# A change to a kernel

A Trainium2 kernel in raw Bass. Each change is traced through the code before it is run; then its result is given, and at the end why.

## The inputs

From the reference program:

~~~python
D_MODEL = 1024
BATCH = 1
SEQ = 256
DEPTH = 1
HEAD_DIM = 64
N_HEADS = 4
BRANCH_W = N_HEADS * HEAD_DIM
N_BRANCH = 4
Q_BLOCK = 128
CMP_BLOCK = 32
SEL_BLOCK = 64
SEL_TOPK = 16
NSA_WINDOW = 512
SWA_WINDOW = 128
SWA_KV_HEADS = 2
RET_CHUNK = 128
RMS_EPS = 1e-6
LN_EPS = 1e-5
NEG_INF = -1e30
TINY = 1e-30
FORCED_SCORE = 1e4
IN_WIDTHS = (
    BRANCH_W, 6 * HEAD_DIM, 3 * N_HEADS, BRANCH_W,
    BRANCH_W, SWA_KV_HEADS * HEAD_DIM, SWA_KV_HEADS * HEAD_DIM, BRANCH_W,
    BRANCH_W, BRANCH_W, BRANCH_W, BRANCH_W,
    BRANCH_W, BRANCH_W, BRANCH_W, BRANCH_W,
)
IN_W = sum(IN_WIDTHS)
IN_OFFSETS = tuple(int(v) for v in np.cumsum(IN_WIDTHS)[:-1])
DEPTH_2 = 2
N_A_LAYERS = DEPTH_2 // 2
N_B_LAYERS = DEPTH_2 - N_A_LAYERS
CONV_WIDTH = 31
DIFF_HEADS = 8
DIFF_HEAD_DIM = 64
DIFF_V_DIM = 2 * DIFF_HEAD_DIM
ROT_DIM = DIFF_HEAD_DIM // 4
ROPE_THETA = 500000.0
MEM_TOKENS = 256
MEM_HEADS = 4
MEM_HEAD_DIM = D_MODEL // MEM_HEADS
SUBLN_EPS = 1e-5
def setup_inputs(seed=0):
    out = dict(first_inputs(seed))
    for name, value in second_inputs(seed + 1).items():
        if name != "x":
            out[name + "_2"] = value
    return out
def setup_inputs(seed=0):
    import zlib
    import numpy as np
    out = dict(_drawn_inputs(seed))
    spreads = {}
    factors = {'b_ada': 3.063,
     'norm_g': 3.098,
     'cmp_pos': 8.0,
     'sink': 8.0,
     'norm_mix_2': 3.468,
     'norm_mem_2': 8.0,
     'norm_ffn_2': 3.117,
     'norm_final_2': 2.963,
     'conv_b_pw1_2': 5.93,
     'conv_ln_g_2': 2.907,
     'conv_ln_b_2': 5.5,
     'conv_b_pw2_2': 3.209,
     'kv_norm_2': 4.857,
     'diff_lambda_k1_2': 4.685,
     'diff_lambda_k2_2': 5.248,
     'diff_subln_g_2': 6.195}
    for name, (base, spread) in spreads.items():
        noise = np.random.default_rng([zlib.crc32(name.encode()), seed]).standard_normal(out[name].shape)
        drawn = base * np.exp(spread * noise) if base else spread * noise
        out[name] = jnp.asarray(drawn.astype(out[name].dtype))
    for name, factor in factors.items():
        out[name] = (out[name] * factor).astype(out[name].dtype)
    return out
~~~

## The kernel

This version passes the check below. Parts that the changes do not touch are left out, as marked.

~~~python
from contextlib import ExitStack
import numpy as np
import concourse.bass as bass
from concourse import mybir
F32 = mybir.dt.float32
F32R = mybir.dt.float32r
I32 = mybir.dt.int32
ALU = mybir.AluOpType
ACT = mybir.ActivationFunctionType
AX = mybir.AxisListType
P = 128
D = 1024
S = 256
NT = S // P
KT = D // P
HD = 64
# ... lines 17 to 20 left out
TAPS = 31
# ... lines 22 to 29 left out
HIGH_ROOM, LOW_ROOM = 8, 16
HIGH_AT = {"turned": 8, "still": 0, "apart": 0}
LOW_AT = {"turned": 16, "still": 8, "apart": 4}
RMS_EPS, LN_EPS = 1e-6, 1e-5
# ... lines 34 to 39 stand in the diff
           "q": ("norm_mix_2", 1, KT), "mem1": ("norm_mem_2", 1, KT), "ffn1": ("norm_ffn_2", 1, KT)}
N_VECTOR_ROWS = sum(n for *_, n in VECTORS.values())
W_A_Q, W_A_KV, W_A_G, W_A_Z = 0, 256, 640, 652
W_B_Q, W_B_K, W_B_V, W_B_Z = 908, 1164, 1292, 1420
W_C_Q, W_C_K, W_C_V, W_C_Z = 1676, 1932, 2188, 2444
W_D_Q, W_D_K, W_D_V, W_D_Z = 2700, 2956, 3212, 3468
COMMON = {"ident": (0, 128), "ones": (128, 128), "causal": (256, 256), "invfreq": (512, 8), "half": (520, 8)}
COMMON_W = 528
FIRST = {"alibi": (0, 1024), "window": (1024, 1024), "decay": (2048, 1024), "strict": (3072, 384),
         "after": (3456, 128), "cmp_bias": (3584, 64), "cmp_mask": (3648, 64), "block": (3712, 256)}
FIRST_W = 3968
def constants():
# ... lines 52 to 60 left out
    first = np.zeros((P, FIRST_W), np.float32)
    k, i = np.arange(P)[:, None], np.arange(2 * P)[None, :]
    gamma = 1.0 - 2.0 ** (-5.0 - np.arange(NH))
    for h in range(NH):
        bias = -slopes[h] * rel
# ... lines 66 to 84 left out
    at = [(ada.shape[1] // 3 * i + q * S, S) for i in (1, 0)]
    return [(pieces, nk, ("first", q, f)) for f, (pieces, nk, _) in zip(range(0, KT, CK), chunks(ada, KT, at))]
def gate_modulation(ada, n):
    return [(pieces, nk, ("gate", n, f)) for f, (pieces, nk, _) in zip(range(0, KT, CK), chunks(ada, KT, [(2 * D + n * CN, CN)]))]
# ... lines 89 to 94 stand in the diff
        for cols in blocks:
            plan.extend(chunks(m, tiles, cols, kind))
    def square(m):
        for f in range(0, KT, CK):
# ... lines 99 to 105 left out
    add(w_in, [(W_C_Q, 512)], kind="still")
    add(w_in, [(W_C_V, 512)])
    gate = [chunk for n in range(2) for chunk in gate_modulation(ada, n)]
    add(w_in, [(W_B_Q, 384)], kind="still")
    add(w_in, [(W_B_V, 384)], [(W_A_KV + 3 * HD, HD), (W_A_KV + 5 * HD, HD + 3 * NH + BW)])
    add(w_in, [(W_A_Q, BW + 3 * HD), (W_A_KV + 4 * HD, HD)], kind="still")
    for i in ORDER:
        gates, branches = ([[(m, tiles, c)] for c in range(0, D, CN)] for m, tiles in ((w["w_merge"][0, i], KT), (w["w_br"][0, i], BW // P)))
        for group in ([gates[0] + gates[1], branches[0] + branches[1]] if i == ORDER[-1] else [gates[0] + branches[0], gates[1] + branches[1]]):
            for m, tiles, c in group:
                add(m, [(c, CN)], tiles=tiles)
            if gate:
                plan.append(gate.pop(0))
    add(w["mem_w_k_2"][0], [(0, CN)], kind="still")
    square(w["w_out"][0])
    add(w["mem_w_k_2"][0], [(CN, CN)], kind="still")
# ... lines 122 to 128 stand in the diff
        even(w["mem_w_v_2"][layer])
    def memory_use(layer):
        even(w["mem_w_q_2"][layer], kind="still")
# ... lines 132 to 166 left out
        self.k, self.name, self.eng = k, name, eng
        self.n, self.met, self.last, self.chunk, self.logs, self.between, self.round = 0, {}, None, 0, False, None, 0
    def tells(self, sem, *events):
        self.n += 1
        self.last = At(self.name, self.n, sem, self.k.counted(sem, 1))
        self.mark(*events)
        return self.k.sem(sem), 1
# ... lines 174 to 178 left out
    def wait_ge(self, *events):
        if self.k.dry:
            return
        for e in events:
            at = self.k.told[e] if isinstance(e, (str, tuple)) else e
            if at is not None and self.met.get(at.line, 0) < at.n:
                self.eng.wait_ge(self.k.sem(at.sem), at.value)
                self.met[at.line] = at.n
class Ring:
    def __init__(self, name, tensors):
        self.name, self.tensors, self.at, self.keys = name, tensors, {}, []
    def take(self, key):
        if key not in self.at:
            self.at[key] = len(self.keys)
            self.keys.append(key)
        return self.of(key)
    def of(self, key):
        return self.tensors[self.at.get(key, 0) % len(self.tensors)]
    def free(self, key):
        return ("free", self.name, key)
    def before(self, key):
        i = self.at.get(key, 0) - len(self.tensors)
        return self.free(self.keys[i]) if i >= 0 else None
class Operand:
    def __init__(self, name, parts, before=None):
# ... lines 204 to 209 left out
    def free(self, chunk):
        return ("taken", self.before, chunk) if self.before else None
class Kernel:
    N_RAW, N_SPLIT = 4, 3
    def __init__(self, nc, ctx, w, out):
        self.nc, self.ctx, self.w, self.out = nc, ctx, w, out
        self.told, self.sems, self.dry = {}, {}, True
# ... lines 217 to 222 left out
        self.at = self.base
# ... lines 224 to 229 left out
    def sb(self, name, shape, dt=F32, at=None):
        n = -(-4 * int(np.prod(shape[1:])) // 32) * 32
        if at is None:
            at, self.at = self.at, self.at + n
            assert self.at <= self.limit, (name, self.at)
        return self.nc.alloc_sbuf_tensor_at(name, list(shape), dt, offset=at)
# ... lines 236 to 241 left out
    def ring(self, name, n, shape):
        return Ring(name, [self.sb(f"{name}{i}", shape) for i in range(n)])
# ... lines 244 to 255 left out
    def counted(self, sem, by):
        self.counts[sem] = self.counts.get(sem, 0) + by
# ... lines 258 to 302 left out
        self.ident, self.ones, self.causal, self.invfreq, self.half = (
            self.common[:, at:at + n] for at, n in (COMMON[name] for name in ("ident", "ones", "causal", "invfreq", "half")))
        self.room(432)
        self.vector_rows = self.sb("vector_rows", [N_VECTOR_ROWS, P])
        at, self.vcol = 0, {}
# ... lines 308 to 315 left out
        self.product = Ring("product", [bank(f"product{i}") for i in range(4)])
        self.small = Ring("small", [bank(f"small{i}") for i in range(4)])
        common_end = self.at
        self.layout_condition()
        self.at = self.after_gate
# ... lines 321 to 323 left out
        self.at = common_end
# ... lines 325 to 331 left out
        self.gate = self.sb("gate", [P, D])
# ... lines 333 to 336 left out
    def layout_branches(self):
# ... lines 338 to 351 left out
        self.z = {b: self.sb("z_" + b, two) for b in "cd"}
        self.z["b"] = self.z["d"]
        self.merged = self.sb("merged", [P, NT, D])
# ... lines 355 to 357 left out
        self.y_ring = self.ring("y", 2, two)
# ... lines 359 to 361 left out
        self.part, self.sink, self.gates_z = self.v_c[:, 0, :], self.sb("sink_row", [P, NH]), self.sb("gates_z_a", [P, NT, 3 * NH + BW])
        self.gates, self.z["a"] = self.gates_z[:, :, 0:3 * NH], self.gates_z[:, :, 3 * NH:]
    def layout_second(self):
        self.junk = self.sb("junk", [P, CN])
        after_junk = self.at
# ... lines 367 to 377 stand in the diff
        self.diff_rings = self.ring("drows", 4, [P, 512]), self.ring("dturned", 2, [P, 512])
        self.at = after_kv
        self.memory_rings = self.ring("mrows", 3, [P, 512]), self.ring("mturned", 2, [P, 512])
        self.q_mem = self.sb("q_mem", [P, KT, S])
# ... lines 382 to 384 left out
        self.at = after_junk
# ... lines 386 to 388 left out
        self.mids = self.ring("mid", 2, [P, CK, S])
        self.up_sums = [self.sb(f"up_sums{b}", [P, 2, S]) for b in range(2)]
        self.ffn_diagonal, self.ffn_roots = self.sb("ffn_diagonal", [P, NT, P]), self.sb("ffn_roots", [P, S])
        self.positions, self.lambda_rows = self.sb("positions", [P, NT], I32), self.sb("lambda_rows", [P, 4, HD])
def weave(tasks, fill=(), limit=3, ahead=False):
# ... lines 394 to 406 left out
    drain(fill)
def interleave(lane, queues, fill, spread=False, ahead=False):
# ... lines 409 to 426 left out
    while more or any(tasks or active for tasks, _, active in queues):
# ... lines 428 to 432 left out
        else:
            drain(row)
# ... lines 435 to 438 left out
        drain(row)
def drain(gen):
    for _ in gen:
        pass
# ... lines 443 to 454 left out
def act_split(k, n):
    if n < len(k.split):
        i, j = k.split[n], n % k.N_SPLIT
        k.act.wait_ge(("weights", i), ("multiplied", n - k.N_SPLIT) if n >= k.N_SPLIT else None)
        k.act.eng.activation(parts_of(k, i, j)[0], raw_of(k, i), ACT.Copy).then_inc(
            *k.act.tells("weights_high", ("weights high", i)))
def vec_split(k, n, gate=True):
# ... lines 462 to 468 left out
def vec_modulation(k, name, n, first):
    V, i = k.vec, k.whole_weights[name, n, first]
    raw, total = raw_of(k, i), modulation_sums(k, name, n)
    V.wait_ge("c silu", ("weights", i), "gate bias" if name == "gate" else None)
# ... lines 473 to 491 left out
def pe_block(k, key, x, tiles, items, order=None, inside={}, early={}):
# ... lines 493 to 500 left out
    for step, (first, part) in enumerate(order):
# ... lines 502 to 530 left out
def pe_apart(k, key, ring, x):
# ... lines 532 to 534 left out
    for step, first in enumerate(range(0, KT, CK)):
# ... lines 536 to 539 left out
        for b in range(CK):
            bank, column = ring.of((key, b)), slice(b * P, (b + 1) * P)
            if step == 0:
                pe.wait_ge(ring.before((key, b)))
# ... lines 544 to 552 left out
def pe_columns(k, key, x, tiles, inside={}, early={}):
    return pe_block(k, key, x, tiles, tokens(), None, inside, early)
def pe_square(k, key, x, inside={}):
# ... lines 556 to 558 left out
    bank = k.small.take(key)
# ... lines 560 to 563 left out
def turned_views(k, key, x, tile0, t, n=CK):
    at = slice(tile0, tile0 + n)
    hi, lo = (v[:, at, t * P:(t + 1) * P] for v in (x.high, x.low))
    return hi, lo, k.small.of(key)[:, 0:P * n].rearrange("p (k n) -> p k n", n=P)
def act_turn(k, key, x, tile0, t, n=CK, scale=1.0):
    hi, _, ps = turned_views(k, key, x, tile0, t, n)
    k.act.wait_ge(x.free(tile0 // CK), ("turned", key))
    k.act.eng.activation(hi, ps, ACT.Copy, scale=scale).then_inc(*k.act.tells("operand_high", ("operand high", key)))
def vec_turn(k, key, x, tile0, t, n=CK, scale=None):
# ... lines 573 to 581 left out
def pool_inverse_root(k, key, sums, width, eps, ready, scale=1.0):
# ... lines 583 to 591 left out
class Norm:
    def __init__(self, k, name, x=None, of=None):
        self.k, self.name, self.x, self.of = k, name, x, of or name
    def views(self, n, t):
        at = slice(n * CN, (n + 1) * CN)
        return self.k.X[:, t, at], self.k.HN[:, t, at], self.k.gains[0][:, at]
    def act(self, n, t):
        x, A, k = self.views(n, t)[0], self.k.act, self.k
# ... lines 600 to 617 left out
        k, key = self.k, (self.name, n, b)
        bank = k.small.take(key)
# ... lines 620 to 631 left out
    def act_turn(self, n):
        A = self.k.act
        for b in range(2):
            key = (self.name, n, b)
            A.wait_ge(self.x.free(n), ("turned", key))
            for hi, _, ps, gain in self.turned(n, b):
                A.eng.activation(hi, ps, ACT.Copy, scale=gain).then_inc(*A.tells("operand_high", ("operand high", key)))
# ... lines 639 to 642 left out
        V = self.k.vec
# ... lines 644 to 650 left out
def pe_add_to_x(k, key, x, norm, inside={}):
# ... lines 652 to 671 left out
def vec_add(k, bank, done, norm, n, t, scale=None, *ready):
    V, x, ps = k.vec, k.X[:, t, n * CN:(n + 1) * CN], k.product.of(bank)[:, :]
    V.wait_ge(done, *ready)
    if scale is None:
        add = V.eng.tensor_tensor(x, x, ps, ALU.add)
    else:
        add = V.eng.scalar_tensor_tensor(x, ps, scale, x, ALU.mult, ALU.add)
    add.then_inc(*V.tells("x_sums", ("x", norm.name, n, t), k.product.free(bank)))
ROWS = {"norm_g": 0, "shift": KT, "scale": 2 * KT}
def pool_condition(k):
# ... lines 682 to 684 left out
    g.eng.memset(k.gate[:, :], 0.0).then_inc(*g.tells("pool_steps"))
    g.wait_ge(g.last)
    g.eng.dma_start(k.gate[0:1, :], w["b_ada"][0:1, 2 * D:3 * D]).then_inc(*k.landed("load_gate_bias", "gate bias"))
    pool_inverse_root(k, "first", k.stat(("sums", "first"), NT), D, RMS_EPS, "first squares")
    at = 0
# ... lines 690 to 696 left out
    key, sums = ("columns", q), modulation_sums(k, "first", q)
    bank = k.small.take(key)
    k.pe.wait_ge(("first", q), "common", k.small.before(key))
    for j in range(4):
        mm = k.pe.eng.matmul(bank[:, j:j + 1], sums[:, j * P:(j + 1) * P], k.ones[:, 0:1], start=j == 0, stop=True, skip_group_check=True)
    mm.then_inc(*k.pe.tells("columns", key))
def pe_turn_x(k, q):
    bank = k.small.take(("x", q))
# ... lines 705 to 710 left out
def pe_condition(k):
    pe, tr = k.pe, k.pe.eng.transpose
    pe.wait_ge("common", "c row")
    tr(k.small.take("c")[:, 0:KT], k.c_row[:, :], k.ident[0:KT, 0:KT]).then_inc(*pe.tells("turned", "c turned"))
    pe.wait_ge("condition rows")
    tr(k.small.take("condition")[:, 0:3 * KT], k.cond_rows[:, :], k.ident[0:3 * KT, 0:3 * KT]).then_inc(*pe.tells("turned", "condition turned"))
    pe_first_columns(k, 0)
    pe_turn_x(k, 0)
def pe_first_block(k):
    pe, begun = k.pe, set()
# ... lines 721 to 750 left out
def act_first_quarter(k, q):
    A, columns, key = k.act, k.stat(("columns", q), 4), ("x", q)
    at, of = slice(q % 2 * 2, q % 2 * 2 + 2), slice(2 * q, 2 * q + 2)
    A.wait_ge(("x turned", q), ("columns copied", q), *([("whole read", q - 2), ("whole split", q - 2)] if q > 1 else []))
    for j in range(2):
        A.eng.activation(k.whole[:, q % 2 * 2 + j, :], k.small.of(key)[:, S * j:S * (j + 1)], ACT.Identity, scale=columns[:, j:j + 1],
                         bias=columns[:, 2 + j:3 + j]).then_inc(*A.tells("whole", ("whole", q), k.small.free(key)))
    A.wait_ge(A.last)
    A.eng.activation(k.H_first.high[:, of, :], k.whole[:, at, :], ACT.Copy).then_inc(*A.tells("operand_high", ("first high", q)))
def act_condition(k):
    A = k.act
# ... lines 762 to 767 left out
    for t in range(NT):
        A.wait_ge(A.last, ("root", "first"))
        A.eng.activation(k.scaled_x[:, t, :], k.X[:, t, :], ACT.Copy, scale=k.stat(("root", "first"), NT)[:, t:t + 1]).then_inc(*A.tells("scaled_x", "scaled x"))
# ... lines 771 to 776 left out
def vec_first_columns(k, q):
    V, columns, ps = k.vec, k.stat(("columns", q), 4), k.small.of(("columns", q))
    gain, bias, scale = (k.cond_cols[:, ROWS[name] + 2 * q:ROWS[name] + 2 * q + 2] for name in ("norm_g", "shift", "scale"))
    V.wait_ge(V.last, ("columns", q))
    V.eng.tensor_tensor(columns[:, 0:2], ps[:, 0:2], scale, ALU.add).then_inc(*V.tells("vec_steps"))
    V.eng.tensor_tensor(columns[:, 2:4], ps[:, 2:4], bias, ALU.add).then_inc(*V.tells("vec_steps", k.small.free(("columns", q))))
# ... lines 783 to 785 left out
    V, at, of = k.vec, slice(q % 2 * 2, q % 2 * 2 + 2), slice(2 * q, 2 * q + 2)
# ... lines 787 to 790 left out
    V = k.vec
    for q in range(QUARTERS):
        for first in range(0, KT, CK):
# ... lines 794 to 806 left out
    at, n = FIRST[name]
    v = k.tables[:, at:at + n]
    return v.rearrange("p (a b) -> p a b", a=dims[0]) if dims else v
def pool_tables(k, names):
    at, end = FIRST[names[0]][0], sum(FIRST[names[-1]])
    k.pool.eng.dma_start(k.tables[:, at:end], k.w["first_constants"][:, at:end]).then_inc(*k.landed("load_" + names[0], *names))
def act_heads(k, key, b, dst, event, *ready):
    A, bank = k.act, k.product.of((key, b))[:, :].rearrange("p (j n) -> p j n", n=S)
# ... lines 815 to 828 left out
    A, w_v, w_z, branch = k.act, vt.shape[-1], zt.shape[-1], key[0]
    for t in range(NT):
        bank = k.product.of((key, t))
# ... lines 832 to 834 left out
    A.logs = False
# ... lines 836 to 852 left out
    V, w_z, branch = k.vec, zt.shape[-1], key[0]
    for t in range(NT):
        bank, z = k.product.of((key, t)), zt[:, t, :]
# ... lines 856 to 875 left out
    bank = k.small.take(key)
# ... lines 877 to 881 left out
    bank, vh, mm = k.small.take(key), slice(h * HD, (h + 1) * HD), k.pe.eng.matmul
# ... lines 883 to 888 left out
    A = k.act
# ... lines 890 to 893 left out
    V = k.vec
# ... lines 895 to 897 left out
    key, y = ("y", branch), k.y_ring.of(branch)
    bank = k.small.take(key)
# ... lines 900 to 919 left out
    A, key = k.act, ("gate", i, n)
    slot = k.sig.take(key)
# ... lines 922 to 937 left out
def vec_merge_branch(k, i, n):
    V, key, gate = k.vec, ("branch", i, n), ("gate", i, n)
    vec_chunk(k)
    slot = k.sig.of(gate)
    for t in range(NT):
        at, g, bank = k.merged[:, t, n * CN:(n + 1) * CN], slot[:, t, :], k.product.of((key, t))[:, :]
# ... lines 944 to 947 left out
            V.eng.scalar_tensor_tensor(g, g, 1.0, bank, ALU.add, ALU.mult).then_inc(*V.tells("vec_steps", k.product.free((key, t))))
# ... lines 949 to 959 left out
    at, n = FIRST[name]
    v = k.tables[:, at:at + n]
    return v.rearrange("p (a b) -> p a b", a=dims[0]) if dims else v
def pool_tables(k, names):
    at, end = FIRST[names[0]][0], sum(FIRST[names[-1]])
# ... lines 965 to 986 left out
    for slot, vector in enumerate((w["final_g"], w["norm_mix_2"][0])):
# ... lines 988 to 996 left out
    V, key, decay = k.vec, ("d", h), table(k, "decay", NH)
    bank, slot = k.small.of(key), k.rows.of(key)
    V.wait_ge("decay", ("scores", key), k.rows.before(key))
    V.eng.tensor_tensor(slot[:, 0:S], bank[:, 0:S], decay[:, h, :], ALU.mult).then_inc(*V.tells("vec_steps"))
# ... lines 1001 to 1004 left out
    V, y, g = k.vec, k.y_ring.of("d"), NT * NH
# ... lines 1006 to 1011 left out
    V.eng.tensor_reduce(sums, o, AX.X, ALU.add).then_inc(*V.tells("vec_steps"))
    V.wait_ge(V.last)
    V.eng.tensor_scalar(mean, sums, 1.0 / HD, None, ALU.mult).then_inc(*V.tells("vec_steps"))
    V.wait_ge(V.last)
    V.eng.tensor_tensor(o, o, wide(mean), ALU.subtract).then_inc(*V.tells("vec_steps"))
    V.wait_ge(V.last)
    V.eng.tensor_tensor(sq, o, o, ALU.mult).then_inc(*V.tells("vec_steps"))
    V.wait_ge(V.last)
    V.eng.tensor_reduce(squares, sq, AX.X, ALU.add).then_inc(*V.tells("vec_steps", "d squares", k.rows.free("d squares")))
    yield
    V.wait_ge(V.last, ("root", "d"))
    V.eng.tensor_tensor(o, o, wide(root), ALU.mult).then_inc(*V.tells("vec_steps"))
def pe_stick(k, h):
    pe, key, n, (rows, turned) = k.pe, ("c", h), S + P, k.stick_rings
# ... lines 1026 to 1028 left out
    sp, sums, after = turned.of(key), k.small.take(("c sums", h)), table(k, "after")
# ... lines 1030 to 1038 left out
    A, key, n, (rows, turned) = k.act, ("c", h), S + P, k.stick_rings
# ... lines 1040 to 1292 left out
def branch_queues(lane, told, d, c, b, a, finish, mem):
    def after(name, n):
        yield from wait_for(told, name, n)
        yield
        norm, gate, turn = finish[name]
# ... lines 1298 to 1314 left out
def slots_branches(k):
    lane, told = Slots(), dict.fromkeys("abcd", 0)
# ... lines 1317 to 1330 left out
    def group(name, heads, t):
# ... lines 1332 to 1349 left out
def pe_branches(k):
    told = dict.fromkeys("abcd", 0)
# ... lines 1352 to 1377 left out
def act_branches(k):
    A, told = k.act, dict.fromkeys("abcd", 0)
# ... lines 1380 to 1426 left out
def vec_branches(k):
    V, told = k.vec, dict.fromkeys("abcd", 0)
# ... lines 1429 to 1484 left out
def pe_first_output(k):
# ... lines 1486 to 1488 left out
    conv = {(1, 36 + 3 * (NT * h + t)): lambda h=h, t=t: pe_turn_conv(k, h, t) for h in range(2) for t in range(NT)}
# ... lines 1490 to 1514 left out
def vec_first_output(k):
# ... lines 1516 to 1532 left out
    for n, t, at in blocks:
        bank, x, hn = ("w_out", 2 * n + t), k.X[:, t, at], k.HN[:, t, at]
        V.wait_ge(("products", "w_out", n + 2), "layer gate")
        V.eng.tensor_tensor(hn, k.product.of(bank)[:, :], k.gate[:, at], ALU.mult).then_inc(*V.tells("vec_steps", k.product.free(bank)))
# ... lines 1537 to 1567 left out
def act_keys_out(k, layer, n):
    A, key = k.act, ("keys", layer, n)
    for b in range(2):
        A.wait_ge(A.last, ("products", key, 1))
        A.eng.activation(k.mem_keys[:, 4 * n + 2 * b:4 * n + 2 * b + 2, :], k.product.of((key, b))[:, :].rearrange("p (k n) -> p k n", n=S),
                         ACT.Copy).then_inc(*A.tells("memory_kv", ("mem keys", layer), k.product.free((key, b))))
def act_values_out(k, layer, n):
    A, key = k.act, ("values", layer, n)
    A.wait_ge(("products", key, 1))
    for t in range(NT):
        A.eng.activation(k.mem_values[:, t, n * CN:(n + 1) * CN], k.product.of((key, t))[:, :], ACT.Copy).then_inc(
# ... lines 1579 to 1589 left out
def pe_memory(k, layer):
    pe, norm = k.pe, k.norms["mem", layer]
    drain(pe_block(k, ("mem q", layer, 0), k.H_mem[layer], KT, FEATURES, inside=norm.pe_behind(0, 1, NARROW_PLACES)))
# ... lines 1593 to 1596 left out
    drain(second)
# ... lines 1598 to 1603 left out
    drain(pe_add_to_x(k, ("mem out", layer), k.o_mem[layer], k.norms["ffn", layer], {
# ... lines 1605 to 1634 left out
def act_memory_q(k, layer, h):
    A, key, (n, b) = k.act, ("mem q", layer, h // 2), (h // 2, h % 2)
    A.wait_ge(("products", key, 1))
    A.eng.activation(k.q_mem[:, 4 * n + 2 * b:4 * n + 2 * b + 2, :], k.product.of((key, b))[:, :].rearrange("p (k n) -> p k n", n=S),
                     ACT.Copy).then_inc(*A.tells("memory_q", ("mem q", layer, h), k.product.free((key, b))))
def act_memory_exp(k, layer, h):
# ... lines 1641 to 1645 left out
    for t in range(NT):
        A.eng.activation(s[:, t, :], ps[:, t, :], ACT.Exp, bias=neg[:, t:t + 1], scale=scales[:, t:t + 1], accum_out=sums[:, t:t + 1]).then_inc(
            *A.tells("exps", ("exp", key), k.small.free((key, "scores"))))
def act_memory(k, layer):
# ... lines 1650 to 1677 left out
    drain(out)
# ... lines 1679 to 1683 left out
def act_attended(k, layer, h):
    hi, _, ps = attended_views(k, layer, h)
    k.act.wait_ge(("mixed", ("mem", layer, h)))
    k.act.eng.activation(hi, ps, ACT.Copy).then_inc(*k.act.tells("operand_high", ("attended high", layer, h)))
# ... lines 1688 to 1708 left out
def vec_memory(k, layer):
# ... lines 1710 to 1736 left out
    drain(out)
# ... lines 1738 to 1744 left out
def pe_feed(k, layer):
    pe, norm, H, hidden = k.pe, k.norms["ffn", layer], k.H_ffn[layer], k.hidden[layer]
    wide2 = FEATURES + [(b + 2, *item) for b, *item in FEATURES]
    for step in pe_block(k, ("both", layer), H, KT, wide2, [(first, banks) for first in range(0, KT, CK) for banks in ((0, 1), (2, 3))],
                         norm.pe_behind(0, 1, NARROW_PLACES)):
        if step == 1:
            key = ("ffn roots", layer)
            bank = k.small.take(key)
            pe.wait_ge(("ffn diagonal", layer), k.small.before(key))
            pe.eng.matmul(bank[:, 0:S], k.ones, k.ffn_diagonal[:, :, :].rearrange("p t n -> p (t n)"), start=True, stop=True).then_inc(
                *pe.tells("spread", key))
    for n in range(1, FULL):
        drain(pe_apart(k, ("ffn gate", layer, n), k.product, H))
        drain(pe_apart(k, ("ffn up", layer, n), k.small, H))
    drain(pe_block(k, ("ffn last", layer), H, KT, FEATURES))
# ... lines 1760 to 1771 left out
def act_feed(k, layer, beside=None):
# ... lines 1773 to 1779 left out
    def ups(n, nb):
        slot = k.mids.of((layer, n))
        for b in range(nb):
            f = CK * n + 2 * b
            A.wait_ge(("hidden", layer, f))
            A.eng.activation(k.hidden[layer].high[:, f:f + 2, :], mid_view(slot, b), ACT.Copy).then_inc(
# ... lines 1786 to 1823 left out
    A.wait_ge(*k.all_ended(("down", layer)), ("ffn end", layer))
def vec_feed(k, layer, beside=None):
# ... lines 1826 to 1843 left out
    def add_parts(ring, key, f, dst, *ready):
        bank = ring.of((key, f))
        V.wait_ge(("products", key, f), *ready)
        V.eng.tensor_reduce(dst, bank[:, :].rearrange("p (i n) -> p n i", n=S), AX.X, ALU.add).then_inc(*V.tells("parts_added", ring.free((key, f))))
# ... lines 1848 to 1875 left out
    for step in range(4):
# ... lines 1877 to 1880 left out
        if step == 1:
            for t in range(NT):
                V.wait_ge(("root", norm.name))
                V.eng.tensor_scalar(k.ffn_diagonal[:, t, :], k.ident, norm.root(t), None, ALU.mult).then_inc(
# ... lines 1885 to 1920 left out
    V.wait_ge(*k.all_ended(("down", layer)), ("ffn end", layer))
def pool_feed(k, layer):
# ... lines 1923 to 1929 left out
    if not after.x:
        for t in range(NT):
            sums, mean = k.stat(("sums", after.name), 2 * NT), k.stat("last means", NT)[:, t:t + 1]
            k.pool.wait_ge(("last squares", 0, t), ("last squares", 1, t))
            k.pool.eng.tensor_scalar(mean, sums[:, t:t + 1], sums[:, NT + t:NT + t + 1], RMS_EPS, ALU.add, ALU.add).then_inc(*k.pool.tells("pool_steps"))
# ... lines 1935 to 1945 stand in the diff
def pool_conv(k):
    g = k.pool
    g.eng.dma_start(k.tap_rows[:, :], k.w["conv_w_dw_2"][0]).then_inc(*k.landed("load_taps", "tap rows"))
    g.wait_ge("conv gains free")
    pool_row(k, "gain1", k.gains[1][:, :], k.w["conv_b_pw2_2"][0], "conv b2")
# ... lines 1951 to 1953 left out
    g.ended("conv")
    g.wait_ge(*k.all_ended("conv"))
def pe_turn_conv(k, h, t):
    pe_turn(k, ("conv", h, t), k.HN[:, t, :], [h * CN + P * i for i in range(CK)], ("conv scaled", t, h))
def square_sums(k, h):
    return k.glu.tensors[0][:, h, :]
def pe_turn_variance(k):
    pe, bank = k.pe, k.small.take("ln variances")
    pe.wait_ge("ln variance", k.small.before("ln variances"))
# ... lines 1963 to 1965 left out
def pe_spread_roots(k):
    pe, bank = k.pe, k.small.take("ln roots")
    pe.wait_ge("ln diagonal", k.small.before("ln roots"))
    pe.eng.matmul(bank[:, 0:S], k.ones, k.diag_root[:, :, :].rearrange("p t n -> p (t n)"), start=True, stop=True).then_inc(*pe.tells("spread", "ln roots"))
def pe_gated(k, f):
# ... lines 1971 to 1973 left out
    for kt in range(KT):
        if kt % CK == 0:
            pe.wait_ge(k.H_conv.ready(kt // CK))
        for half in range(2):
            mm = pe.eng.matmul(bank[:, half * S:(half + 1) * S], raw[:, kt, half * P:(half + 1) * P], k.whole_conv[:, kt, :], start=kt + half == 0,
                               stop=True, skip_group_check=True)
# ... lines 1980 to 2015 stand in the diff
    pe.wait_ge("mean_of", k.small.before("ln means"))
    for f in order:
        pe.wait_ge(("conv out", f))
        mm = pe.eng.matmul(bank[:, 0:S], k.mean_of[:, :], k.conv_out[:, f, :], start=f == order[0], stop=f == order[-1])
# ... lines 2020 to 2028 left out
    drain(fill)
    pe.ended("conv")
    drain(pe_add_to_x(k, "pw2", k.H_ln, k.norms["mem", 0]))
def act_turn_conv(k):
    for t in range(NT):
        key = ("conv", 0, t)
        ps, whole = turned_conv(k, 0, t)
        k.act.wait_ge(k.H_conv.free(0), ("turned", key))
        k.act.eng.activation(whole, ps, ACT.Copy).then_inc(*k.act.tells("whole_conv", k.H_conv.ready(0), k.small.free(key)))
def act_conv(k):
    A = k.act
    for t in range(NT):
        A.wait_ge("two roots")
        A.eng.activation(k.HN[:, t, 0:CN], k.HN[:, t, 0:CN], ACT.Copy, scale=k.two_roots[:, NT + t:NT + t + 1]).then_inc(
# ... lines 2043 to 2080 stand in the diff
    for h in range(2):
        at = slice(h * CK, (h + 1) * CK)
        A.wait_ge(("ln centred", h))
        A.eng.activation(sq[:, at, :], k.conv_out[:, at, :], ACT.Square).then_inc(*A.tells("ln_squares", ("ln squared", h)))
    next(fill, None)
    next(fill, None)
    for h in range(2):
        A.wait_ge(("ln scaled", h))
        for f in range(h * CK, (h + 1) * CK):
            y = k.conv_out[:, f, :]
            A.eng.activation(y, y, ACT.Silu, scale=k.vcol["ln_g"][:, f:f + 1], bias=k.vcol["ln_b"][:, f:f + 1]).then_inc(*A.tells("ln_silu", ("ln silu", h)))
    drain(fill)
    A.ended("conv")
    drain(act_add_to_x(k, k.norms["mem", 0]))
    A.wait_ge(*k.all_ended("conv"))
def vec_conv(k):
    V, pad = k.vec, TAPS - 1
    u, y = k.conv_in, k.conv_out
    for t in range(NT):
        V.wait_ge("two roots")
        V.eng.tensor_scalar(k.HN[:, t, CN:D], k.HN[:, t, CN:D], k.two_roots[:, NT + t:NT + t + 1], None, ALU.mult).then_inc(
            *V.tells("conv_scaled_too", ("conv scaled", t, 1)))
    fill = k.fills["vec"]
    next(fill)
    for t in range(NT):
        key = ("conv", 1, t)
        ps, whole = turned_conv(k, 1, t)
        V.wait_ge(k.H_conv.free(1), ("turned", key))
        V.eng.tensor_copy(whole, ps).then_inc(*V.tells("whole_conv_too", k.H_conv.ready(1), k.small.free(key)))
# ... lines 2110 to 2115 stand in the diff
    def residual(t):
# ... lines 2117 to 2127 stand in the diff
                V.wait_ge(told[f])
                V.eng.scalar_tensor_tensor(y[:, f, :], src, wt, y[:, f, :], ALU.mult, ALU.add).then_inc(*V.tells("taps_vec", ("conv out", f)))
            told[f] = V.last
            yield
    waiting, active = {f: taps_of(f) for f in VEC_TILES}, []
    def some_taps(n, last):
        for _ in range(n):
            for f in VEC_TILES:
                if len(active) < 2 and f <= last and f in waiting:
                    active.append(waiting.pop(f))
            if active:
                task = active.pop(0)
                if next(task, "end") != "end":
                    active.append(task)
    for g in range(0, KT, 4):
        V.wait_ge(V.last, ("tap rows turned", g))
        V.eng.tensor_copy(k.taps[:, g:g + 4, :], k.small.of(("tap rows", g))[:, :].rearrange("p (k n) -> p k n", n=P)[:, :, 0:TAPS]).then_inc(
# ... lines 2145 to 2156 stand in the diff
    for h in range(2):
        at = slice(h * CK, (h + 1) * CK)
        V.wait_ge("ln means")
# ... lines 2160 to 2165 left out
    V.eng.tensor_scalar(k.variance[:, :], k.small.of("ln squares")[:, 0:S], LN_EPS, None, ALU.add).then_inc(
        *V.tells("ln_variance", "ln variance", k.small.free("ln squares")))
# ... lines 2168 to 2170 left out
    V.eng.tensor_copy(root, k.small.of("ln variances")[:, 0:NT]).then_inc(*V.tells("ln_variance", "ln variances", k.small.free("ln variances")))
    for t in range(NT):
        V.wait_ge("ln root")
        V.eng.tensor_scalar(k.diag_root[:, t, :], k.ident, root[:, t:t + 1], None, ALU.mult).then_inc(*V.tells("ln_diagonal", "ln diagonal"))
# ... lines 2175 to 2186 left out
    drain(fill)
    V.ended("conv")
    drain(vec_add_to_x(k, "pw2", k.norms["mem", 0]))
    V.wait_ge(*k.all_ended("conv"))
# ... lines 2191 to 2255 left out
def act_turn_heads(k, name, dst, n, t):
    A, key = k.act, (name, n, t)
    A.wait_ge(("turned", key))
    A.eng.activation(dst[:, n * CK:n * CK + 4, t * P:(t + 1) * P], k.small.of(key)[:, :].rearrange("p (k n) -> p k n", n=P), ACT.Copy).then_inc(
        *A.tells("heads", (name, n), k.small.free(key)))
def act_to_heads(k, name, n, t, bank, done, *ready):
    A, dst = k.act, k.attended[:, t, n * CN:(n + 1) * CN]
    A.wait_ge(("root", "kv"), done, *ready)
    A.eng.activation(dst, k.product.of(bank)[:, 0:CN], ACT.Copy, scale=k.norms["after", 0].root(t)).then_inc(
# ... lines 2265 to 2280 left out
def pool_differential(k):
# ... lines 2282 to 2287 left out
    k.pool.wait_ge(*k.all_ended("subnorm"), "differential end")
def pe_differential(k):
# ... lines 2290 to 2303 left out
    told = {"groups": 0, "halves": 0}
    def fill():
# ... lines 2306 to 2315 left out
        drain(project)
    filling = fill()
    drain(queries(0))
    next(filling)
    pe.wait_ge(("k heads", 1), "diff values")
    def group(heads, t):
# ... lines 2322 to 2358 left out
def act_differential(k):
# ... lines 2360 to 2371 left out
    for step in range(4):
# ... lines 2373 to 2378 left out
        if step >= 2:
            n = step - 2
            for t in range(NT):
                bank = ("w_v", 2 * n + t)
                A.wait_ge(("root", "kv"), ("products", "w_v", step))
                A.eng.activation(k.vals[:, t, n * CN:(n + 1) * CN], k.product.of(bank)[:, 0:CN], ACT.Copy, scale=k.norms["after", 0].root(t)).then_inc(
# ... lines 2385 to 2391 left out
    told = {"groups": 0, "halves": 0}
    def fill():
# ... lines 2394 to 2419 left out
        drain(project)
# ... lines 2421 to 2427 left out
    def group(heads, t):
        nh, nk, key = len(heads), P * (t + 1), ("diff", heads[0], t)
        for c in range(2):
# ... lines 2431 to 2433 left out
            for i in range(nh):
                A.eng.activation(s[:, i, :], s[:, i, :], ACT.Exp, bias=neg[:, i:i + 1], scale=scale, accum_out=sums[:, i:i + 1]).then_inc(
# ... lines 2436 to 2442 left out
        for i, h in enumerate(heads):
            A.eng.activation(k.attended[:, t, h * P:(h + 1) * P], k.small.of((key, "mixed"))[:, i * P:(i + 1) * P], ACT.Copy, scale=sum0[:, i:i + 1]).then_inc(
# ... lines 2445 to 2456 left out
    A.wait_ge(*k.all_ended("subnorm"), "differential end")
def vec_differential(k):
# ... lines 2459 to 2481 left out
    told = {"groups": 0, "halves": 0}
    def fill():
# ... lines 2484 to 2493 left out
        drain(project)
    filling = fill()
    drain(queries(0))
    next(filling)
    scale = HD ** -0.5
    def group(heads, t):
# ... lines 2500 to 2549 left out
    V.wait_ge(*k.all_ended("subnorm"), "differential end")
def pe_vectors(k):
    n, bank = N_VECTOR_ROWS, k.small.take("vectors")
    k.pe.wait_ge("vectors", k.small.before("vectors"))
    k.pe.eng.transpose(bank[:, 0:n], k.vector_rows[:, :], k.ident[0:n, 0:n]).then_inc(*k.pe.tells("turned", "vectors turned"))
# ... lines 2555 to 2651 left out
~~~

## The check

Each version is built for the chip and then run in the instruction-level simulator with its race detector on. The run must end, and the outputs must be finite and agree with the reference within bounds. A version can fail by a data race, a semaphore race, a deadlock, NaN or inf, wrong values, a read of memory that it has not written, or a refusal by the build. The simulator fills memory that was never written with NaN and refuses most reads of bytes that still belong to an earlier tile. The race detector takes semaphore waits and drains, with what follows from them, as order. Queue order serves between TensorE's matmuls and transposes, except in the row-tile case below; on another engine it does not order a compute instruction's write after an earlier compute instruction's read, whatever the distance. It also counts as data races, when nothing orders them, two engines on one PSUM bank and 32-partition quadrant, reads included; two matmuls from different row tiles of one tiling mode into one bank and quadrant; and two Pool instructions in which different Q7 cores both read or both write the same 16 partitions, the cores being counted from each operand's start partition. A wait on an engine's compute instruction covers its earlier compute instructions. Most reads of SBUF or PSUM bytes last written under another tensor's name are refused, padding included.

## Change 1, to the kernel above

~~~diff
--- before.py
+++ after.py
@@ -34,6 +34,8 @@
 NEG = -1e30
 TINY = 1e-30
 LAMBDA_INIT = 0.8 - 0.6 * float(np.exp(-0.3))
+PE_TILES, VEC_TILES = (5, 6, 7), (0, 1, 2, 3, 4)
+MATRICES, PAD = 4, (TAPS - 1) // 2
 TWO_PI = 2.0 * float(np.pi)
 VECTORS = {"b_pw1": ("conv_b_pw1_2", 0, 2 * KT), "b_dw": ("conv_b_dw_2", 0, KT), "ln_g": ("conv_ln_g_2", 0, KT), "ln_b": ("conv_ln_b_2", 0, KT),
            "subln_g": ("diff_subln_g_2", 0, 1), "mem0": ("norm_mem_2", 0, KT), "ffn0": ("norm_ffn_2", 0, KT), "kv": ("kv_norm_2", None, KT),
@@ -89,6 +91,7 @@
 def first_weights(w_in, q):
     view = w_in.rearrange("(k p) n -> p k n", p=P)[:, 2 * q:2 * q + 2, :]
     return [([(view[:, :, c:c + CN], CN) for c in (W_D_Q, W_D_V)], 2, ("whole", q))]
+CONV_ORDER = (0, 1, 5, 2, 3, 6, 4, 7)
 def weight_plan(w):
     plan = []
     def add(m, *blocks, tiles=KT, kind="turned"):
@@ -122,7 +125,7 @@
     pw1 = w["conv_w_pw1_2"][0].rearrange("(k p) n -> p k n", p=P)
     values = [chunk for c in range(0, D, CN) for chunk in chunks(w["mem_w_v_2"][0], KT, [(c, CN)])]
     plan.extend(values[:2])
-    for f in range(KT):
+    for f in CONV_ORDER:
         plan.append(([(pw1[:, :, c + f * P:c + (f + 1) * P], P) for c in (0, D)], KT, ("gated", f)))
     def memory(layer):
         even(w["mem_w_k_2"][layer], kind="still")
@@ -367,11 +370,13 @@
         self.rotated = self.ring("rotated", 2, [P, 4 * DH * ROT // 2])
         self.mem_keys, self.mem_values = self.sb("mem_keys", [P, KT, S]), self.sb("mem_values", [P, NT, D])
         after_kv = self.at
-        self.conv_in, self.conv_out = self.sb("conv_in", [P, KT, TAPS - 1 + S]), self.sb("conv_out", [P, KT, S])
-        self.taps, self.tap_rows = self.sb("taps", [P, KT, TAPS]), self.sb("tap_rows", [TAPS, D])
-        self.glu, self.diagonals = self.ring("glu", 2, [P, 2, S]), self.ring("diagonal", 4, [P, 4, P])
+        self.conv_in, self.conv_out = self.sb("conv_in", [P, len(VEC_TILES), TAPS - 1 + S]), self.sb("conv_out", [P, KT, S])
+        self.taps, self.variance = self.sb("taps", [P, KT, TAPS]), self.sb("ln_variance", [P, S], at=self.at + 4 * KT * TAPS)
+        self.tap_rows = self.sb("tap_rows", [TAPS, D])
+        self.glu, self.diagonals = self.ring("glu", 2, [P, 2, S]), self.ring("diagonal", 8, [P, MATRICES, P])
+        self.stacked, self.phase_taps = self.sb("stacked", [P, HD]), self.sb("phase_taps", [P, len(PE_TILES), 2, TAPS + 1])
+        self.phases = self.sb("phases", [P, len(PE_TILES), 2, PAD + S // 2])
         self.mean_of, self.diag_root = self.sb("mean_of", [P, P]), self.sb("diag_root", [P, NT, P])
-        self.variance = self.sb("ln_variance", [P, S])
         self.at = after_kv
         self.vals, self.attended = self.sb("vals", [P, NT, D]), self.sb("attended", [P, NT, D])
         self.q_t, self.k_t = self.sb("q_t", [P, DH, S]), self.sb("k_t", [P, DH, S])
@@ -1935,11 +1940,12 @@
             k.pool.wait_ge(k.pool.last)
             k.pool.eng.tensor_tensor(after.root(t), mean, k.half[:, 0:1], ALU.pow).then_inc(*k.pool.tells("roots", ("last root", t)))
     k.pool.wait_ge(*k.all_ended(("down", layer)), ("ffn end", layer))
-ON_PE = 2
-VEC_TILES, PE_TILES = list(range(KT - ON_PE)), list(range(KT - ON_PE, KT))
-SHARED_TILE, VEC_TAPS = VEC_TILES[-1], TAPS - 2
-TAP_GROUPS = [(SHARED_TILE, range(VEC_TAPS, TAPS))] + [(f, range(g, min(g + 4, TAPS))) for f in PE_TILES for g in range(0, TAPS, 4)]
-ROUNDS = 1 + ON_PE * (1 + TAPS // 8)
+TAP_BLOCKS = [(f, g) for f in PE_TILES for g in range(2)]
+SLOTS = (TAPS + 1) // 2 // MATRICES
+BEHIND_GATED = {2: [(5, 0)], 3: [(5, 1)], 4: [(6, 0)], 7: [(6, 1), (7, 0), (7, 1)]}
+VEC_TAPS = {0: 16, 1: 16, 5: 16, 2: 24, 3: 24, 6: 16, 4: 24, 7: 0}
+def diagonal_number(f, g, slot):
+    return TAP_BLOCKS.index((f, g)) * SLOTS + slot
 def steps(gen, n):
     for _ in range(n):
         next(gen, None)
@@ -1980,36 +1986,33 @@
     mm.then_inc(*pe.tells("products", ("products", key), ("weights low", i), k.H_conv.taken(0), k.H_conv.taken(1)))
 def turned_conv(k, h, t):
     return k.small.of(("conv", h, t))[:, 0:CK * P].rearrange("p (k n) -> p k n", n=P), k.whole_conv[:, h * CK:(h + 1) * CK, t * P:(t + 1) * P]
+def pe_taps(k, f, g):
+    pe, key = k.pe, ("taps", f)
+    bank = k.small.take(key)
+    pe.wait_ge(("phases", f), k.small.before(key))
+    for slot in range(SLOTS):
+        n = diagonal_number(f, g, slot)
+        matrices = k.diagonals.of(n)
+        pe.wait_ge(("diagonal", n))
+        for i in range(MATRICES):
+            m = slot * MATRICES + i
+            mm = pe.eng.matmul(bank[:, g * P:(g + 1) * P], matrices[:, i, :], k.phases[:, PE_TILES.index(f), g, m:m + P], start=g + m == 0, stop=True,
+                               skip_group_check=True)
+        mm.then_inc(*pe.tells("taps", ("taps", f, g), k.diagonals.free(n)))
 def pe_conv(k):
     pe, fill = k.pe, k.fills["pe"]
     steps(fill, 2)
     pe.mark("conv turned")
-    def tap_products():
-        yield
-        for n, (f, group) in enumerate(TAP_GROUPS):
-            if n == 0 or group[0] == 0:
-                bank = k.small.take(("taps", f))
-                pe.wait_ge(("glu", f), k.small.before(("taps", f)))
-            slot = k.diagonals.of(n)
-            pe.wait_ge(("diagonal", n))
-            for i, tap in enumerate(group):
-                mm = pe.eng.matmul(bank[:, 0:S], slot[:, i, :], k.conv_in[:, f, tap:tap + S], start=tap in (0, VEC_TAPS) and i == 0, stop=tap == TAPS - 1)
-            mm.then_inc(*pe.tells("taps", ("taps", f), k.diagonals.free(n)))
-            if n % 2:
-                yield
-    pe_taps = tap_products()
     for g in range(0, KT, 4):
         bank = k.small.take(("tap rows", g))
         pe.wait_ge("tap rows", k.small.before(("tap rows", g)))
         for i in range(4):
             tr = pe.eng.transpose(bank[:, i * P:i * P + TAPS], k.tap_rows[:, (g + i) * P:(g + i + 1) * P], k.ident[0:TAPS, 0:TAPS])
         tr.then_inc(*pe.tells("turned", ("tap rows turned", g)))
-    for f in range(KT):
+    for f in CONV_ORDER:
         pe_gated(k, f)
-    next(pe_taps)
-    for i in range(ROUNDS):
-        next(pe_taps, None)
-    drain(pe_taps)
+        for block in BEHIND_GATED.get(f, ()):
+            pe_taps(k, *block)
     next(fill, None)
     order = PE_TILES + VEC_TILES
     bank = k.small.take("ln means")
@@ -2043,38 +2046,71 @@
             *A.tells("conv_scaled", ("conv scaled", t, 0)))
     fill = k.fills["act"]
     next(fill)
-    def diagonal(n):
-        if n < len(TAP_GROUPS):
-            f, group = TAP_GROUPS[n]
-            slot = k.diagonals.take(n)
-            A.wait_ge(k.diagonals.before(n))
-            for i, tap in enumerate(group):
-                A.eng.activation(slot[:, i, :], k.ident, ACT.Copy, scale=k.taps[:, f, tap:tap + 1]).then_inc(*A.tells("diagonals", ("diagonal", n)))
-    def tap_products():
-        for n in range(3):
-            diagonal(n)
-        yield
-        for n, (f, group) in enumerate(TAP_GROUPS):
-            diagonal(n + 3)
-            if group[-1] == TAPS - 1:
-                A.wait_ge(("taps", f))
-                A.eng.activation(k.conv_out[:, f, :], k.small.of(("taps", f))[:, 0:S], ACT.Identity, bias=k.vcol["b_dw"][:, f:f + 1]).then_inc(
-                    *A.tells("taps_biased", ("conv out" if f in PE_TILES else "conv begun", f), k.small.free(("taps", f))))
-            if n % 2:
-                yield
-    pe_taps = tap_products()
-    for f in range(KT):
+    def gate(f):
         slot, key = k.glu.take(f), ("gated", f)
         A.wait_ge(A.last, ("products", key), k.glu.before(f))
         A.eng.activation(slot[:, 0, :], k.product.of(key)[:, S:2 * S], ACT.Sigmoid, bias=k.vcol["b_pw1"][:, KT + f:KT + f + 1]).then_inc(
             *A.tells("glu_gates", ("glu gates", f)))
-        if f == 0:
-            A.wait_ge("taps")
-        if f == VEC_TILES[-1]:
-            next(pe_taps)
-    for i in range(ROUNDS):
-        next(pe_taps, None)
-    drain(pe_taps)
+    def diagonals(first, end):
+        for n in range(first, end):
+            (f, g), slot = TAP_BLOCKS[n // SLOTS], n % SLOTS
+            matrices, taps = k.diagonals.take(n), k.phase_taps[:, PE_TILES.index(f), g, :]
+            A.wait_ge(k.diagonals.before(n))
+            for i in range(MATRICES):
+                for r in range(2):
+                    tap = 2 * (slot * MATRICES + i) + 1 - r
+                    A.eng.activation(matrices[:, i, r * HD:(r + 1) * HD], k.stacked[:, :], ACT.Copy, scale=taps[:, tap:tap + 1]).then_inc(
+                        *A.tells("diagonals", ("diagonal", n)))
+    def to_phases(f):
+        A.wait_ge(("glu", f))
+        for g in range(2):
+            for s in range(2):
+                A.eng.activation(k.phases[s * HD:(s + 1) * HD, PE_TILES.index(f), g, PAD:PAD + S // 2],
+                                 k.conv_out[g * HD:(g + 1) * HD, f, :].rearrange("p (n s) -> p s n", s=2)[:, s, :], ACT.Copy).then_inc(
+                    *A.tells("phases", ("phases", f)))
+    def from_phases(f, g):
+        A.wait_ge(("taps", f, g))
+        for r in range(2):
+            A.eng.activation(k.conv_out[g * HD:(g + 1) * HD, f, :].rearrange("p (n r) -> p r n", r=2)[:, r, :],
+                             k.small.of(("taps", f))[r * HD:(r + 1) * HD, g * P:(g + 1) * P], ACT.Copy).then_inc(
+                *A.tells("taps_copied", *([k.small.free(("taps", f))] if g + r == 2 else [])))
+        if g:
+            y = k.conv_out[:, f, :]
+            A.wait_ge(A.last)
+            A.eng.activation(y, y, ACT.Identity, bias=k.vcol["b_dw"][:, f:f + 1]).then_inc(*A.tells("taps_biased", ("conv out", f)))
+    A.wait_ge("taps", "stacked")
+    for g in range(2):
+        for s in range(2):
+            A.eng.activation(k.phase_taps[s * HD:(s + 1) * HD, :, g, 1 - s:1 - s + TAPS], k.taps[g * HD:(g + 1) * HD, PE_TILES[0]:KT, :],
+                             ACT.Copy).then_inc(*A.tells("phase_taps"))
+    A.wait_ge(A.last)
+    diagonals(0, 2)
+    gate(0)
+    diagonals(2, 4)
+    gate(1)
+    diagonals(4, 6)
+    gate(5)
+    diagonals(6, 8)
+    to_phases(5)
+    gate(2)
+    diagonals(8, 11)
+    from_phases(5, 0)
+    gate(3)
+    diagonals(11, 15)
+    from_phases(5, 1)
+    gate(6)
+    diagonals(15, 16)
+    to_phases(6)
+    gate(4)
+    diagonals(16, 19)
+    from_phases(6, 0)
+    diagonals(19, 20)
+    gate(7)
+    to_phases(7)
+    diagonals(20, 24)
+    from_phases(6, 1)
+    from_phases(7, 0)
+    from_phases(7, 1)
     next(fill, None)
     sq = k.HN[:, :, :].rearrange("p t (k n) -> p (t k) n", n=S)
     A.wait_ge("conv turned")
@@ -2110,6 +2146,9 @@
     next(fill)
     V.mark("conv gains free")
     V.eng.memset(u[:, :, 0:pad], 0.0).then_inc(*V.tells("vec_steps"))
+    V.eng.memset(k.phases[:, :, :, 0:PAD], 0.0).then_inc(*V.tells("vec_steps"))
+    V.eng.memset(k.phase_taps[:, :, :, :], 0.0).then_inc(*V.tells("vec_steps"))
+    V.eng.tensor_tensor(k.stacked[:, :], k.ident[:, 0:HD], k.ident[:, HD:P], ALU.add).then_inc(*V.tells("stacked", "stacked"))
     V.wait_ge(V.last)
     V.eng.memset(k.mean_of[:, :], 1.0 / D).then_inc(*V.tells("mean_of", "mean_of"))
     told = {}
@@ -2117,11 +2156,9 @@
         V.wait_ge("conv b2", "two roots")
         V.eng.scalar_tensor_tensor(k.X[:, t, :], k.X[:, t, :], k.two_roots[:, t:t + 1], k.gains[1][:, :], ALU.mult, ALU.add).then_inc(*V.tells("residuals"))
     def taps_of(f):
-        for tap in range(VEC_TAPS if f == SHARED_TILE else TAPS):
+        for tap in range(TAPS):
             src, wt = u[:, f, tap:tap + S], k.taps[:, f, tap:tap + 1]
-            if f == SHARED_TILE and tap == 0:
-                told[f] = ("conv begun", f)
-            if tap == 0 and f != SHARED_TILE:
+            if tap == 0:
                 V.wait_ge(("glu", f))
                 V.eng.tensor_scalar(y[:, f, :], src, wt, k.vcol["b_dw"][:, f:f + 1], ALU.mult, ALU.add).then_inc(*V.tells("taps_vec", ("conv out", f)))
             else:
@@ -2145,12 +2182,14 @@
             *V.tells("tap_columns", "taps", k.small.free(("tap rows", g))))
     for t in range(NT):
         residual(t)
-    for f in range(KT):
+    last = 0
+    for f in CONV_ORDER:
         slot, key = k.glu.of(f), ("gated", f)
         V.wait_ge(("products", key), ("glu gates", f))
-        V.eng.scalar_tensor_tensor(u[:, f, pad:pad + S], k.product.of(key)[:, 0:S], k.vcol["b_pw1"][:, f:f + 1], slot[:, 0, :], ALU.add, ALU.mult).then_inc(
+        V.eng.scalar_tensor_tensor(u[:, f, pad:pad + S] if f in VEC_TILES else y[:, f, :], k.product.of(key)[:, 0:S], k.vcol["b_pw1"][:, f:f + 1], slot[:, 0, :], ALU.add, ALU.mult).then_inc(
             *V.tells("glu", ("glu", f), k.product.free(key), k.glu.free(f)))
-        some_taps(16 if f else 12, f)
+        last = f if f in VEC_TILES else last
+        some_taps(VEC_TAPS[f], last)
     some_taps(KT * (TAPS + 1), KT)
     next(fill, None)
     means = k.small.of("ln means")[:, 0:S].unsqueeze(1).broadcast_to((P, CK, S))
~~~

### Trace

1. Hunks in order.
- Constants: `PE_TILES` (5,6,7), `VEC_TILES` 0..4, `MATRICES` 4, `PAD` 15.
- `CONV_ORDER`, used for the weight plan of the "gated" chunks.
- Layout: `conv_in` shrinks to 5 tiles; `variance` is placed with `at=`; the diagonal ring grows to 8; new `stacked`, `phase_taps` [P,3,2,32], `phases` [P,3,2,143].
- `TAP_BLOCKS` (6), `SLOTS` 4, `BEHIND_GATED`, `VEC_TAPS`.
- `pe_taps`: 16 matmuls per (f,g) into small bank ("taps", f).
- `act_conv`: `gate`, `diagonals`, `to_phases`, `from_phases`, four `phase_taps` copies.
- `vec_conv`: two memsets, `stacked`, GLU output into `conv_out` for PE tiles.

2. Space. `conv_in` goes from 9152 to 5728 bytes (−3424), `variance` −1024, diagonals +8192, `stacked` +256, `phase_taps` +768, `phases` 3432 rounded to 3456. Net +8224. The region starts at `after_kv` and is shared with `vals`, `attended`, `q_t`, `k_t` and the diff rings; the limit is in lines left out, so no total can be formed.

3. Alias of `variance`. The tuple evaluates `sb("taps")` first, which advances `self.at` by 992 (4·8·31, a multiple of 32). Then `at=self.at + 992` is computed. So `variance` does not start at `tap_rows` but 992 bytes into it. `tap_rows` is 4096 bytes per partition; `variance` covers bytes 992..2016 of it, clear of `taps` and `glu`. Is the write ordered after the reads of `tap_rows`? TensorE's transposes tell ("tap rows turned", g); VectorE waits for both before its tap copies, and those follow the DMA through "tap rows". The `variance` write comes later on VectorE, and its readers use its own name. Closed.

4. Operands. `stacked` adds two slices of `ident`, both from partition 0, so the same quadrant. The ScalarE copies into `phase_taps` and `phases` read 64 partitions from g·64 and write 64 from s·64, with one tensor input and no pointer operand. The bias is added separately over all 128 partitions. The scale `taps[:, tap:tap+1]` spans 128 partitions like `stacked`. On ScalarE moving data between partition starts the Trainium skill does not say; this stays an open risk of refusal.

5. Arithmetic. `stacked[p,c]` is 1 where p mod 64 = c. `phase_taps[s·64+c, g, j]` = tap j−1+s of channel g·64+c, zero outside. Matrix m, half r scales by column 2m+1−r, which is tap 2m−r+s. `phases[s·64+c, col]` = u[2(col−15)+s]. Output time 2n+r needs u[2n+r+tap−30] = u[2(n+m−15)+s], which is column n+m, as `m:m + P` gives. m=0, r=1, s=0: column 0, memset zero (tap −1). m=15, r=0, s=1: column 31, zero (tap 31). m=15, r=0, s=0: column 31 holds tap 30. The last slice is 15:143, inside 143. The sums agree.

6. PSUM flags. `start=g + m == 0` clears the bank's bits once; g=1 writes columns 128..255 with bits clear, overwrites at m=0, then adds. This is the idiom of disjoint columns in the Trainium skill, "PSUM — Partial Sum Buffer".

7. Initial writes. VectorE memsets `phases` and `phase_taps`, then tells "stacked". ScalarE runs `A.wait_ge("taps", "stacked")`, covering the memsets, before writing `phase_taps`, then `A.wait_ge(A.last)` before `diagonals` reads it. TensorE reaches the pad through ("phases", f). Ordered.

8. Does the bank ("taps", f) see two engines at once? `pe_taps(5,0)` and `pe_taps(5,1)` share the key, so one bank, all four quadrants. ScalarE `from_phases(5, 0)` waits ("taps",5,0) and reads columns 0..127 of that bank. TensorE's order is gated 2, taps(5,0), gated 3, taps(5,1). What does taps(5,1) wait for?
- ("phases",5) and `small.before`: both met already.
- ("diagonal", 4..7): made in `diagonals(4, 6)` and `diagonals(6, 8)`, before `from_phases(5, 0)`.
- Through `pe_gated(3)`: its first lines are left out. A wait on `product.before` reaches the free of gated f four places back (f=0), told by VectorE after gate(0) only. Its weight waits reach DMA landings; a raw slot is released by ("weights low", i), told by TensorE itself.
ScalarE's `gate(3)` comes after `from_phases(5, 0)`, but it waits on TensorE, not the reverse. No printed wait makes taps(5,1) follow the read in `from_phases(5, 0)`, and that read waits only on (5,0). The two are unordered on one bank and quadrant. The Trainium skill, "PSUM — Partial Sum Buffer", states that different addresses in one bank and quadrant still collide; the check counts it as a data race.

9. The other tiles. taps(6,1) waits ("diagonal", 12..15), made before `from_phases(6, 0)`; `pe_gated(7)` precedes it, with product free of gated 2 at most. Unordered again. For tile 7, taps(7,1) needs diagonals 20..23 only, and `from_phases(7, 0)` waits ("taps",7,0), so it can start while TensorE writes (7,1). The same conflict, with TensorE running the two blocks back to back.

10. Deadlock before that? Diagonals 0..7 have no predecessor. `diagonals(8, 11)` needs frees 0..2 from taps(5,0), which needs `to_phases(5)`, issued earlier. `diagonals(11, 15)` needs frees 3..6 from (5,0) and (5,1); (5,1) needs gated 3 only. This corrects part of step 8's picture: ScalarE does later wait on (5,1), but after `from_phases(5, 0)`, which leaves the read unordered. 15 needs free 7; 16..19 need (6,0), after gated 4 and `to_phases(6)`, both earlier. 20..23 need (6,1), after gated 7. Small ring: takes are two tap-row banks, then taps 5, 6, 7; taps 7 follows the first tap-row bank, freed by VectorE. GLU slots are taken in `CONV_ORDER` on both engines. No cycle is printed.

11. `conv_out` reuse. VectorE writes `y[:, 5]`, `to_phases(5)` reads after ("glu",5), `from_phases` overwrites after ("taps",5,g), which follows ("phases",5). Ordered through TensorE. The bias waits `A.last`. `some_taps` indexes `u[:, f]` for f ≤ 4 only.

12. Forecast. Values, space alias and ring waits close. The PSUM bank shared by `from_phases(f, 0)` and `pe_taps(f, 1)` has no ordering wait for any of three tiles, on every schedule. A build refusal over space or partition-shifted copies is possible but not shown. The expected first failure is the data race on bank ("taps", 5).

Verdict before the run: it fails with a data race (chance of passing: 5 in 100).

### Result

The version failed with a data race.

~~~text
PsumBankConflict: PSUM bank conflict (core 0): PE WRITE(small1) and the earlier Activation READ(small1) both use PSUM bank 5, partitions 0-31, and nothing orders them: the earlier instruction is Activation instruction #312 and engine PE is only synchronized with Activation instructions through #286.
Prior Instruction I-4008 : ACT Activation wait:S[taps]>=4 out=[dt.float32@conv_out_118_set+1280:[[2048, 64], [2, 128]]] in=[dt.float32@small1_set:[[512, 64], [1, 128]], 0, 1, 0] func=ActivationFunctionType.Copy  update:S[taps_copied]++1
Current Instruction I-3503 :  PE Matmult out=[dt.float32@small1_set+128:[[512, 128], [1, 128]]] in=[dt.float32@phases_134_set+143:[[858, 128], [1, 128]], dt.float32@diagonal4_128_set:[[512, 128], [1, 128]]] start_tensor_calc=False stop_tensor_calc=True tile_size=(128, 128) tile_position=(0, 0) 
~~~

## Trying a fix

Step 8 found this: `small1` is the shared bank ("taps", 5). The Activation read of 64 partitions is `from_phases(5, 0)`, the PE write at +128 is `pe_taps(5, 1)`. Giving each (f, g) its own bank supplies the separation, for steps 8 and 9 alike.

~~~diff
--- before.py
+++ after.py
@@ -1988,5 +1988,5 @@
     return k.small.of(("conv", h, t))[:, 0:CK * P].rearrange("p (k n) -> p k n", n=P), k.whole_conv[:, h * CK:(h + 1) * CK, t * P:(t + 1) * P]
 def pe_taps(k, f, g):
-    pe, key = k.pe, ("taps", f)
+    pe, key = k.pe, ("taps", f, g)
     bank = k.small.take(key)
     pe.wait_ge(("phases", f), k.small.before(key))
@@ -1997,5 +1997,5 @@
         for i in range(MATRICES):
             m = slot * MATRICES + i
-            mm = pe.eng.matmul(bank[:, g * P:(g + 1) * P], matrices[:, i, :], k.phases[:, PE_TILES.index(f), g, m:m + P], start=g + m == 0, stop=True,
+            mm = pe.eng.matmul(bank[:, g * P:(g + 1) * P], matrices[:, i, :], k.phases[:, PE_TILES.index(f), g, m:m + P], start=m == 0, stop=True,
                                skip_group_check=True)
         mm.then_inc(*pe.tells("taps", ("taps", f, g), k.diagonals.free(n)))
@@ -2073,6 +2073,6 @@
         for r in range(2):
             A.eng.activation(k.conv_out[g * HD:(g + 1) * HD, f, :].rearrange("p (n r) -> p r n", r=2)[:, r, :],
-                             k.small.of(("taps", f))[r * HD:(r + 1) * HD, g * P:(g + 1) * P], ACT.Copy).then_inc(
-                *A.tells("taps_copied", *([k.small.free(("taps", f))] if g + r == 2 else [])))
+                             k.small.of(("taps", f, g))[r * HD:(r + 1) * HD, g * P:(g + 1) * P], ACT.Copy).then_inc(
+                *A.tells("taps_copied", *([k.small.free(("taps", f, g))] if r else [])))
         if g:
             y = k.conv_out[:, f, :]
~~~

Six keys now follow the two tap-row keys in the ring of four. (6,0) and (6,1) wait for VectorE's tap-row copies. (7,0) and (7,1) wait for `from_phases(5, 0)` and `from_phases(5, 1)`, both issued before `to_phases(7)`, so no cycle appears. Each block starts its own sum with `start=m == 0`. No SBUF is added. Later users of the ring shift by three banks, and a fault after the first race may still show. Chance of passing: 82 in 100.

The patched version passed the check.

The run confirms that a separate turn of the ring for each (f, g) removes the conflict and that the ring's new waits close without a deadlock. The six keys share four banks, so "its own bank" holds only for a turn: (7, g) takes the bank of (5, g) again, after that block's copies; the patched version was not run on a chip. The patch cures the fault and keeps the early copies in `from_phases(f, 0)`. It takes three more turns of the four-bank ring: `pe_taps(7, 0)` and `pe_taps(7, 1)` now wait for the copies of tile 5.

## Why change 1 failed

The rule is in the message and in the Trainium skill, "PSUM — Partial Sum Buffer": two engines on one bank and quadrant collide even on disjoint columns. On a chip (not run), an overlap would raise `PSUM_COLLISION` and could corrupt the copied values. Before the change ScalarE read a tile's bank once, after the group that ends at `TAPS - 1`, and the next matmuls into that bank waited for its release through `k.small.before`.

The trace in hindsight. Step 8 decided it. Steps 8 and 9 rested on the left-out opening of `pe_gated`; for tile 5 the message confirms how far TensorE was synchronized. The ring count in step 10 also assumed no `small` take in left-out lines. The conflicts of step 9 on tiles 6 and 7 were not reported, the run stopping at tile 5; the patched version no longer has them. The doubts of steps 2 and 4 are settled for the build and simulator: the layout and the partition-shifted ScalarE copies were accepted, and both stand in the patched version.

To carry over. When a change evacuates part of a PSUM bank early while later matmuls fill other columns of it, check that each remaining matmul into that bank and quadrant waits for the read, or that the read waits for the last of them. Disjoint columns give no protection; separate banks or separate quadrants do.
